# A change to a kernel

A Trainium2 kernel in Tile. Each change is traced through the code before it is run; then its result is given, and at the end why.

## The inputs

From the reference program:

~~~python
D_MODEL = 1024
BATCH = 1
SEQ = 1024
DEPTH = 2
GRID_W = 64
CTX_LEN = 256
HEAD_DIM = 64
A_HEADS = 8
A_KV_HEADS = 2
B_HEADS = 8
NB_KH_MAX = 8
NB_KW = 16
C_HEADS = 16
C_KV_HEADS = 2
C_WINDOW = 128
Q_BLOCK = 128
D_FF = 2816
CONV_W = 3
ROPE_THETA = 10000.0
LN_EPS = 1e-5
RMS_EPS = 1e-6
NEG = -1e30
DN_ALPHA = (2 * DEPTH) ** 0.25
DN_BETA = (8 * DEPTH) ** -0.25
N_EVEN = (DEPTH + 1) // 2
N_ODD = DEPTH // 2
A_Q = A_HEADS * HEAD_DIM
A_KV = A_KV_HEADS * HEAD_DIM
B_W = B_HEADS * HEAD_DIM
EVEN_IN = A_Q + 2 * A_KV + 3 * B_W
EVEN_MIX = A_Q + B_W
C_Q = C_HEADS * HEAD_DIM
C_KV = C_KV_HEADS * HEAD_DIM
ODD_IN = C_Q + 2 * C_KV
ODD_MIX = C_Q
kernel_name = 'hybrid_dit_gqa_natten_swa_convffn'
_drawn_inputs = setup_inputs
def setup_inputs(seed: int = 0) -> dict:
    key = jax.random.key(seed)
    ks = jax.random.split(key, 24)
    nrm = jax.random.normal
    f32 = jnp.float32
    return {
        'x': nrm(ks[0], (BATCH, SEQ, D_MODEL), f32),
        'c': nrm(ks[1], (BATCH, D_MODEL), f32),
        'ctx': nrm(ks[2], (BATCH, CTX_LEN, D_MODEL), f32),
        'c_ctx': nrm(ks[3], (D_MODEL,), f32),
        'ada_w': nrm(ks[4], (DEPTH, D_MODEL, 6 * D_MODEL), f32) * (0.5 * D_MODEL ** -0.5),
        'ada_b': nrm(ks[5], (DEPTH, 6 * D_MODEL), f32) * 0.02,
        'ln_g': 1.0 + 0.02 * nrm(ks[6], (DEPTH, 2, D_MODEL), f32),
        'ln_b': 0.02 * nrm(ks[7], (DEPTH, 2, D_MODEL), f32),
        'ev_w_in': nrm(ks[8], (N_EVEN, D_MODEL, EVEN_IN), f32) * D_MODEL ** -0.5,
        'ev_w_out': nrm(ks[9], (N_EVEN, EVEN_MIX, D_MODEL), f32) * (EVEN_MIX ** -0.5 * DN_BETA),
        'ev_q_gain': 1.0 + 0.02 * nrm(ks[10], (N_EVEN, HEAD_DIM), f32),
        'ev_k_gain': 1.0 + 0.02 * nrm(ks[11], (N_EVEN, HEAD_DIM), f32),
        'ev_rpb': 0.5 * nrm(ks[12], (N_EVEN, B_HEADS, 2 * NB_KH_MAX - 1, 2 * NB_KW - 1), f32),
        'od_w_in': nrm(ks[13], (N_ODD, D_MODEL, ODD_IN), f32) * D_MODEL ** -0.5,
        'od_w_out': nrm(ks[14], (N_ODD, ODD_MIX, D_MODEL), f32) * (ODD_MIX ** -0.5 * DN_BETA),
        'od_sink': nrm(ks[15], (N_ODD, C_HEADS), f32),
        'ffn_w_up': nrm(ks[16], (DEPTH, D_MODEL, 2 * D_FF), f32) * D_MODEL ** -0.5,
        'ffn_conv_w': nrm(ks[17], (DEPTH, CONV_W, 2 * D_FF), f32) * CONV_W ** -0.5,
        'ffn_conv_b': 0.02 * nrm(ks[18], (DEPTH, 2 * D_FF), f32),
        'ffn_w_down': nrm(ks[19], (DEPTH, D_FF, D_MODEL), f32) * (D_FF ** -0.5 * DN_BETA),
    }
def setup_inputs(seed=0):
    import zlib
    import numpy as np
    out = dict(_drawn_inputs(seed))
    spreads = {}
    factors = {'ctx': 5.948,
     'ada_b': 6.028,
     'ev_q_gain': 8.0,
     'ev_k_gain': 8.0,
     'ev_rpb': 42.631,
     'od_sink': 42.365,
     'ffn_conv_b': 8.0}
    for name, (base, spread) in spreads.items():
        noise = np.random.default_rng([zlib.crc32(name.encode()), seed]).standard_normal(out[name].shape)
        drawn = base * np.exp(spread * noise) if base else spread * noise
        out[name] = __import__('jax').numpy.asarray(drawn.astype(out[name].dtype))
    for name, factor in factors.items():
        out[name] = (out[name] * factor).astype(out[name].dtype)
    return out
~~~

## The kernel

This version passes the check below. Parts that the changes do not touch are left out, as marked.

~~~python
import math
from contextlib import ExitStack
import concourse.bass as bass
import concourse.tile as tile
from concourse import mybir
from concourse.masks import make_identity
from concourse._compat import with_exitstack
F = mybir.dt.float32
R = mybir.dt.float32r
AF = mybir.ActivationFunctionType
ALU = mybir.AluOpType
AX = mybir.AxisListType
# ... lines 13 to 35 left out
def f32(ap):
    return ap.bitcast(F)
class Kern:
# ... lines 39 to 45 left out
    def pool(self, name, bufs=1, side=None, space=None):
# ... lines 47 to 55 left out
    def at(self, pool, dims, tag, off, pad=512, dt=R, bufs=None):
# ... lines 57 to 75 left out
        self.raw = ctx.enter_context(self.pool("raw", bufs=2))
# ... lines 77 to 93 left out
    def split(self, src, n, shape=None, lo_eng=None, pool=None):
        nc = self.nc
        out = []
        for s in src:
# ... lines 98 to 103 left out
            nc.scalar.copy(hi, s)
# ... lines 105 to 119 left out
    def cols_late(self, tp, ppool, rows, tag, pool=None, bufs=1, bank="small"):
# ... lines 121 to 127 left out
        def make():
            ps = self.t(ppool, [128, 512], bank)
            nc.tensor.transpose(ps[:, :n], rt[:n, :], self.ident[:n, :n])
            ct = self.t(pool or self.cst, [128, n], tag)
            nc.vector.tensor_copy(ct, ps[:, :n])
            return ct
        return make
# ... lines 135 to 140 left out
    def ada_first(self, tp, wp, pt, acc, m0):
# ... lines 142 to 154 left out
        def products(j, *qs):
            s = slice(j % 2 * 128, j % 2 * 128 + 128)
            for q in qs:
# ... lines 158 to 165 left out
                if q == 3:
                    ar[j] = self.t(tp, [128, 128], "ar", bufs=2)
                    nc.scalar.copy(ar[j], acc[:, s])
# ... lines 169 to 279 left out
    def ada_late(self, tp, bank, acc, br, l, v, part, o, W, i):
        nc = self.nc
        hl = self.t(tp, [128, 2, W], "ahl", R, bufs=2)
        nc.scalar.copy(hl[:, 0], acc)
        nc.vector.tensor_sub(hl[:, 1], acc, f32(hl[:, 0]))
        def late():
            ps = bank()
            nc.tensor.matmul(ps[:, :W], self.ones, hl[:, 0], start=True, stop=False)
            nc.tensor.matmul(ps[:, :W], self.ones, hl[:, 1], start=False, stop=True)
# ... lines 289 to 291 left out
    def ada_sum(self, tp, bank, acc, l, v, part, o, W):
        nc = self.nc
        hl = self.t(tp, [128, 2, W], "ahl", R, bufs=1)
        nc.scalar.copy(hl[:, 0], acc)
        nc.vector.tensor_sub(hl[:, 1], acc, f32(hl[:, 0]))
        yield
        ps = bank()
        nc.tensor.matmul(ps[:, :W], self.ones, hl[:, 0], start=True, stop=False)
        nc.tensor.matmul(ps[:, :W], self.ones, hl[:, 1], start=False, stop=True)
# ... lines 301 to 305 left out
    def mod_late(self, tp, pp, lg, lb, mods, tag, bufs=1, bank="small", eng=None):
# ... lines 307 to 312 left out
        def make():
            ct = cols()
            out = []
            for i in range(len(mods)):
                o = 16 + 16 * i
                ab = self.t(self.cst, [128, 2, 8], tag + f"ab{i}")
                s1 = self.t(self.cst, [128, 8], tag + f"s{i}")
                eng.tensor_scalar(s1, ct[:, o + 8 : o + 16], 1.0, 1.0, ALU.add, ALU.mult)
                eng.tensor_mul(ab[:, 0], ct[:, 0:8], s1)
                eng.tensor_mul(ab[:, 1], ct[:, 8:16], s1)
                eng.tensor_add(ab[:, 1], ab[:, 1], ct[:, o : o + 8])
                out.append(ab)
            return out
        return make
# ... lines 327 to 347 left out
    def build_hT(self, st, pp, xn, ab, hi, lo, bufs=2, tags=("tr", "tr"), eng=None,
                 qs=(0, 1)):
# ... lines 350 to 417 left out
    def hi_lo(self, st, ps, m, n, tag, scale=None):
        nc = self.nc
        hl = self.t(st, [128, 2, 512], tag, R, bufs=None if st is self.ring else 2)
        h, l = (hl[:, i, : m * n].rearrange("p (m n) -> p m n", n=n) for i in range(2))
        if scale is None:
            nc.scalar.copy(h, ps)
# ... lines 424 to 437 left out
    def put_v(self, st, ps, nh, dst):
        nc = self.nc
        v = self.t(st, [128, nh, HD], "vst", bufs=2)
        nc.scalar.copy(v, ps.rearrange("p (h d) -> p h d", d=HD))
        nc.sync.dma_start(dst, v)
    def l0_project(self):
# ... lines 444 to 446 left out
        H = [
            (self.at(hp, (KT, n), f"hh{i}", o, o), self.at(hp, (KT, n), f"hl{i}", 0, 0))
# ... lines 449 to 481 left out
        def scaled(i, k, ps):
# ... lines 483 to 490 left out
            if k % 2:
                nc.scalar.copy(hi, sg[:, :n])
# ... lines 493 to 793 left out
    def evict(self, dst, src, eng=None):
        if eng is not None:
            return (self.nc.vector.tensor_copy if eng == "D" else self.nc.scalar.copy)(dst, src)
# ... lines 797 to 800 left out
        else:
            self.nc.scalar.copy(dst, src)
# ... lines 803 to 870 left out
    def pv4_banks(self, tp, pt, O, P, cols, vv, vts, dst, sp, queue):
        nc = self.nc
        m = len(cols)
        def bank(i):
# ... lines 875 to 883 left out
            def late():
# ... lines 885 to 890 left out
                if i == m - 1:
                    y = self.t(sp, [128, 2, 128], "y", bufs=3)
                    nc.scalar.copy(y.rearrange("p a b -> p (a b)"), O)
# ... lines 894 to 1068 left out
    def slices_b(self, pools, es, eb):
# ... lines 1070 to 1161 left out
        def banks(j, gs, box, engs):
# ... lines 1163 to 1165 left out
            def done():
                y = self.t(sp, [128, 256], "yb", bufs=2)
                nc.scalar.copy(y, box["duo"]["O"][:, :256])
# ... lines 1169 to 1228 left out
    def split_out(self, w, r):
        self.nc.scalar.copy(w[:, 0], r)
# ... lines 1231 to 1244 left out
    def out_weight(self, w_out, k, h, r):
# ... lines 1246 to 1248 left out
        def split(*i):
            if 0 in (i or (0,)):
                self.wout[k, h] = self.t(self.ring, [128, 2, 512], "w", R)
                self.nc.scalar.copy(self.wout[k, h][:, 0], r)
# ... lines 1253 to 1256 left out
    def out_y(self, yT, t, rs):
# ... lines 1258 to 1270 left out
        def split(*x):
            for i, r in enumerate(rs):
                s = slice(i * n, (i + 1) * n)
                if x in ((), (0, i)):
                    nc.scalar.copy(self.y0[0][:, s], r)
# ... lines 1276 to 1280 left out
    def out_project(self, w_out, yT, order, xsrc, gate_of, finish, st, wx, pp,
# ... lines 1282 to 1304 left out
        for t in order:
# ... lines 1306 to 1310 left out
            else:
# ... lines 1312 to 1314 left out
                for q in range(2):
                    s = slice(4 * q, 4 * q + 4)
                    yr = f32(yl[:, s])
                    nc.scalar.copy(yh[:, s], yr)
# ... lines 1319 to 1402 left out
    def conv_cols(self, l, tp, pp):
# ... lines 1404 to 1410 left out
        def make():
            out = []
            for g in f:
                c = g()
                out += [c[:, 0:NF], c[:, NF:]]
                yield out
        return make()
# ... lines 1418 to 1427 left out
    def ffn(self, pu0, h, xsrc, gate_row, norm, W, dT, finish):
# ... lines 1429 to 1431 left out
        NP = NF // 2
# ... lines 1433 to 1439 left out
        with ExitStack() as es, self.tc.manual_schedule(engines=every):
# ... lines 1441 to 1449 left out
            u, rows, raws, gts, wd, gb, make = W["u"], {0: W["d"]}, {3: W["r"]}, {}, {}, [], {}
# ... lines 1451 to 1465 left out
            def load_sum(m):
                sums[m], make[m] = self.load_T(
                    hTp, lambda c: self.t(raw, [128, 4, 4, 64], "raw"), dT, m, 0
                )
            for f in range(1, NP + 2):
# ... lines 1471 to 1500 left out
                if c < NP:
                    nc.vector.tensor_mul(a, a, g)
                    gts[c] = self.t(gp, [128, 2, T], "gT", R)
                    nc.scalar.copy(gts[c][:, 0], a)
# ... lines 1505 to 1514 left out
                if 16 <= f < 20:
                    make[(f - 16) // 2](*((1, 2) if f % 2 else (0,)))
# ... lines 1517 to 1618 left out
                self.t(self.ring, [128, 2, 512], "w").rearrange("p m (k j) -> p m k j", k=4)
                for _ in range(2)
            ]
            self.tlast = tt = [m[i // 2][:, i % 2] for i in range(4)]
        else:
            m = self.t(st, [128, 4, 4, 128], "tt")
            tt = [m[:, i] for i in range(4)]
        b11, b21 = self.b1
        b12, b22 = sg
        nc.vector.tensor_sub(tt[0], b12, b11)
        nc.vector.tensor_sub(tt[1], b22, tt[0])
        nc.vector.tensor_sub(tt[2], b22, b12)
        nc.vector.tensor_sub(tt[3], b21, tt[1])
        if t < NLAT - 1:
            nc.gpsimd.dma_start(dT[:, :, t - 4].rearrange("m p k j -> p m k j"), m)
    def first_parts(self, l):
        def f():
            W = self.all_parts(self.up_raws(l, 0))
            self.early = (W, self.up_raws(l, 1))
        return f
    def up_raws(self, l, p):
        up = self.io["up"][l].rearrange("(k p) n -> p k n", p=128)
        out = []
        for pool, c in ((self.raw, p * 128), (self.ur, DFF + p * 128)):
            r = self.t(pool, [128, 8, 128], "raw")
            self.nc.sync.dma_start(r, up[:, :, c : c + 128])
            out += [r[:, :4], r[:, 4:]]
        return out
    def up_parts(self, raws):
        nc = self.nc
        a11, a12, a21, a22 = raws
        src = [a11, a21, a12, a22, a21, a22, a12]
        out = [None] * 7
        def half(i, v):
            return out[i][:, v].rearrange("p (k n) -> p k n", k=4)
        def call(what, i):
            if what == "h":
                out[i] = self.t(self.ring, [128, 2, 512], "w", R)
                nc.scalar.copy(half(i, 0), src[i])
            elif what == "l":
                nc.vector.tensor_sub(half(i, 1), src[i], f32(half(i, 0)))
            elif i == 1:
                nc.vector.tensor_add(a21, a21, a22)
            else:
                x, y = {4: (a21, a11), 5: (a22, a21), 6: (a12, a21)}[i]
                nc.vector.tensor_sub(x, x, y)
        return out, call
    def some_parts(self, call, which):
        for i in which:
            if i in (1, 4, 5, 6):
                call("s", i)
            call("h", i)
            call("l", i)
    def all_parts(self, raws):
        out, call = self.up_parts(raws)
        self.some_parts(call, range(7))
        return out
    def product(self, w, r, ps, first):
        nc = self.nc
        for k in range(4):
            s = slice(k * 128, (k + 1) * 128)
            for i, (a, b) in enumerate(((0, 0), (0, 1), (1, 0))):
                nc.tensor.matmul(
                    ps, w[:, a, s], r[b][:, k], start=first and k + i == 0,
                    stop=k == 3 and i == 2, skip_group_check=True,
                )
    def load_T(self, tp, stage, dT, m, off, late=False):
        nc = self.nc
        h, lo = (self.at(tp, (4, 512), f"T{m}{x}", o, o) for x, o in (("h", off), ("l", 0)))
        rs = [stage(c) for c in range(2)]
        n, J = dT.shape[2], dT.shape[4]
        part = [(0, 0, n // 2), (1, n // 2, n - 1), (1, n - 1, n)]
        def rows(c, a, b):
            if J == 128 and b == n:
                return self.tlast[m].unsqueeze(1)
            r = rs[c].rearrange("p a k j -> p (a k j)").rearrange(
                "p (t k j) -> p t k j", k=4, j=J
            )
            return r[:, a - c * n // 2 : b - c * n // 2]
        def load(i):
# ... lines 1699 to 1710 stand in the diff
             early=None, px=None, ahead=None, fill=None, last=6, share=(7, (1, 2, 4, 5, 6))):
        nc, io, d = self.nc, self.io, self.d
        cc = self.conv[l]
        NP = NF // 2
        E = mybir.EngineType
        every = {E.PE, E.Activation, E.DVE, E.Pool, E.SP}
        with ExitStack() as es:
            tp = es.enter_context(self.pool("hT2", side="right"))
            up = es.enter_context(self.pool("fu"))
            pu = es.enter_context(self.pool("fup", space=PSUM))
            def stage(m):
                names = (("cv", "cv"), ("ua", "ua"), ("cv", "cv"), ("ug", "ua"))[m]
                return lambda c: self.t(
                    up, [128, 4, 4, 64], names[c], bufs=1 if names[c] == "ug" else 2
                )
            ah, al, bh, bl = B
            b21, b22 = ((bh[:, :, h], bl[:, :, h]) for h in range(2))
            ga, wd, gp, rp = {}, {}, [None], [self.raw, self.ur]
            dn = io["down"][l].rearrange("(f p) n -> p f n", p=128)
            def load(i):
                if i >= 2 * NP:
                    return
                n, f = i // NP, i % NP
                if f % 2 == 0:
                    rp.append(rp.pop(0))
                    r = self.t(rp[0], [128, 2, 512], "raw")
                    nc.sync.dma_start(r, dn[:, f : f + 2, n * 512 : (n + 1) * 512])
                    wd[i], wd[i + 1] = self.split([r[:, 0], r[:, 1]], 512)
                rp.append(rp.pop(0))
                r = self.t(rp[0], [128, D], "raw")
                nc.sync.dma_start(r, d["g"][f])
                ga[i] = []
                for h in range(2):
                    ring = i < 4 or (h == 0 and i % share[0] in share[1])
                    w = self.t(self.ring if ring else gp[0], [128, 2, 512], "w", R)
                    s = r[:, h * 512 : (h + 1) * 512]
                    nc.scalar.copy(w[:, 0], s)
                    nc.vector.tensor_sub(w[:, 1], s, f32(w[:, 0]))
                    ga[i].append(w)
            side = self.ada_ahead(up, jobs[:10], nc.sync)
            def cols(ps):
                return ps.rearrange("p (s r c) -> p s r c", r=8, c=8) if l == 0 else ps
            def centre(u, f):
                cv = self.t(up, [128, TLAT], "cv", bufs=2)
                nc.scalar.activation(
                    cv, u, AF.Identity, bias=cc[3][:, f : f + 1], scale=cc[1][:, f : f + 1]
                )
                return cv
            def sides(cv, u, f):
                n = TLAT - 1
                for o, i, x in ((1, 0, 0), (0, 1, 2)):
                    nc.vector.scalar_tensor_tensor(
                        cv[:, o : o + n], u[:, i : i + n], cc[x][:, f : f + 1],
                        cv[:, o : o + n], ALU.mult, ALU.add,
                    )
            class conv:
                def __init__(s, ua, ug, p):
                    s.u, s.p = (ua, ug), p
                def a1(s):
                    s.a = centre(s.u[0], s.p)
                def a2(s):
                    sides(s.a, s.u[0], s.p)
                def g1(s):
                    s.g = centre(s.u[1], s.p + NP)
                def g2(s):
                    sides(s.g, s.u[1], s.p + NP)
                def silu(s):
                    nc.scalar.activation(s.g, s.g, AF.Silu)
                def store(s):
                    nc.vector.tensor_mul(s.a, s.a, s.g)
                    nc.gpsimd.dma_start(d["g"][s.p], s.a)
            class none:
                def __getattr__(s, x):
                    return int
            pre = [] if px is None else [0, 1]
            if pre:
                W = early[0][0]
            else:
                W, raws = early
            more = [m for m in (0, 1, 2, 3) if m not in T]
            make = {}
# ... lines 1792 to 1800 stand in the diff
                for ps in (Y, Q):
                    nc.tensor.matmul(ps, ah[:, 0, :128], ah[:, 0], start=True, stop=True)
            with self.tc.manual_schedule(engines=every):
                for m in range(4):
                    if m == 2 and 0 in make:
                        make_T(0)
                        make_T(1)
                    get_T(m)
                    for p in pre if m == 1 else []:
                        X, Y, Q = YQ[p] = (early["x", p],) + tuple(
                            self.t(pu, [128, 512], f"{x}{p}") for x in "yq"
                        )
                        adds(Y, Q)
                        nc.scalar.copy(Y, X)
                        self.product(early[p][0][2], b21, X, False)
                for p in range(NP):
                    W2, call = [], lambda *x: None
                    if p == 0 and pre:
                        W2, call0 = early[1]
                        call = lambda what, i: i in (0, 2) or call0(what, i)
                    elif p == 0:
                        W2, call0 = raws
                        call = lambda what, i: (what, i) == ("s", 1) or call0(what, i)
                    elif p + 1 < NP:
                        W2, call = self.up_parts(raws)
                    if p in pre:
                        X, Y, Q = YQ[p]
                    else:
                        X = self.t(px or pu, [128, 512], f"x{p % 2}")
                        Y, Q = (self.t(pu, [128, 512], f"{x}{p % 2}") for x in "yq")
                    V = self.t(pu, [128, 512], f"v{p % 2}")
                    if p < 2 and p not in pre:
                        adds(Y, Q)
                    ua = self.t(up, [128, TLAT], "ua", bufs=2)
                    ug = self.t(up, [128, TLAT], "ug")
                    u0, u1, v0, v1 = (view(u, h) for u in (ua, ug) for h in range(2))
                    if p not in pre:
                        self.product(W[0], (ah, al), X, True)
                    if late_l:
                        late_l("l", 5)
                        late_l("l", 6)
                    if p not in pre:
                        nc.scalar.copy(Y, X)
                    if p == NP - 1:
                        load(0)
                    call("s", 1)
                    call("h", 0)
                    c.a1()
                    self.product(W[1], T[0], V, True)
                    if p + 2 < NP:
                        raws = self.up_raws(l, p + 2)
                    nc.scalar.copy(u1, cols(V))
                    if p == 0:
                        make_T(2)
                    call("h", 1)
                    c.g1()
                    call("l", 0)
                    c.a2()
# ... lines 1859 to 1865 stand in the diff
                    if p not in pre:
                        self.product(W[2], b21, X, False)
                    nc.scalar.copy(u0, cols(X))
                    c.silu()
                    call("h", 3)
                    call("s", 4)
                    call("l", 2)
                    self.product(W[5], T[2], Q, False)
                    call("h", 4)
# ... lines 1875 to 1880 stand in the diff
                    call("s", 5)
                    call("s", 6)
                    nc.vector.tensor_tensor(u1, u1, cols(Y), ALU.add)
                    self.product(W[3], T[3], Q, False)
                    nc.scalar.copy(v0, cols(Q))
                    call("h", 5)
                    call("h", 6)
                    next(side, None)
                    if p == NP - 1:
                        load(1)
                    c = conv(ua, ug, p)
                    W, late_l = W2, call
                for _ in side:
                    pass
                load(2)
                for x in (c.a1, c.g1, c.a2, c.g2, c.silu, c.store):
                    x()
                load(3)
        for hp in reversed(hps):
            hp.__exit__(None, None, None)
        self.ur_ctx.__exit__(None, None, None)
        with ExitStack() as es, self.tc.manual_schedule(engines=every):
            zp = es.enter_context(self.pool("fz"))
            gp[0] = es.enter_context(self.pool("fgs", bufs=2 * last + 2 - len(share[1])))
            pd = es.enter_context(self.pool("fd", space=PSUM))
            z = [self.t(zp, [128, D], f"z{t}") for t in range(NLAT)]
            s6 = [self.t(zp, [128, 2, 6], f"s6{t}") for t in range(NLAT)]
            gate = self.t(zp, [128, D], "gate")
            def mm(i, t, ps):
                w, x = ga[i][t // 4], wd[i]
                c = slice((t % 4) * 128, (t % 4) * 128 + 128)
                self.mm3(ps, w[:, 0, c], w[:, 1, c], x[:, 0], x[:, 1],
                         i % NP == 0, i % NP == NP - 1)
            def add(n, t, tt):
                s = slice(n * 512, (n + 1) * 512)
                nc.vector.tensor_add(z[t][:, s], z[t][:, s], tt)
                nc.vector.bn_stats(s6[t][:, n], z[t][:, s])
            es2 = ExitStack()
            rp[:] = [es2.enter_context(self.pool("fr", bufs=6, side="right"))]
            with ExitStack() as e2:
                tp = e2.enter_context(self.pool("ft", side="right"))
                gb = [self.t(tp, [128, D], f"gb{x}") for x in range(2)]
                def rows(t):
                    nc.sync.dma_start(z[t], xsrc(t))
                def scale(t):
                    nc.vector.tensor_mul(z[t], z[t], gb[0])
                    nc.vector.tensor_add(z[t], z[t], gb[1])
                bank = [self.t(pd, [128, 512], f"d{t}") for t in range(NLAT)]
                side = self.ada_ahead(tp, jobs[10:], nc.gpsimd)
                tts = []
                for i in range(NP):
                    for j in range(4 if i == 0 else i + last, i + last + 1):
                        load(j)
                    if i == 1:
                        for x, row in zip(gb, norm):
                            self.bcast(x, row)
                        self.bcast(gate, gate_row)
                    if 2 <= i < 2 + NLAT:
                        rows(i - 2)
                    for t in range(NLAT):
                        mm(i, t, bank[t])
                        if i == NP - 1:
                            tts.append(self.t(tp, [128, 512], "tt", bufs=NLAT))
                            nc.vector.tensor_mul(tts[t], bank[t], gate[:, :512])
                    if i == 2:
                        for x in gb:
                            nc.vector.tensor_scalar(x, x, ALPHA, None, ALU.mult)
                    if 4 <= i < 4 + NLAT:
                        scale(i - 4)
                    if i:
                        next(side, None)
                bank = [self.t(pd, [128, 512], f"d{t}") for t in range(NLAT)]
                for i in range(NP, NP + 4):
                    load(i + last)
                    for t in range(NLAT):
                        mm(i, t, bank[t])
                    next(side, None)
                    for t in (2 * (i - NP), 2 * (i - NP) + 1):
                        add(0, t, tts[t])
                for _ in side:
# ... lines 1961 to 2029 left out
    def ffn7(self, l, B, hps, T, dT, xsrc, gate_row, view, begin, finish, norm,
# ... lines 2031 to 2033 left out
        NP = NF // 2
# ... lines 2035 to 2037 left out
        with ExitStack() as es:
# ... lines 2039 to 2069 left out
            def load(j):
# ... lines 2071 to 2076 left out
                    nc.sync.dma_start(r[:, 1:], right(s + 1, 1))
                else:
                    nc.sync.dma_start(r[:, :m], right(s, m))
                nc.sync.dma_start(g[:, :m], Gv[:, s : s + m])
                pool = wp if j >= 3 and j % 7 == 6 else self.ring
                for i, w in enumerate(self.split([r[:, i] for i in range(m)], 512, pool=pool)):
                    wd[s + i] = w
                if j < 3:
                    for i, w in enumerate(self.split([g[:, i] for i in range(m)], 512)):
                        ga[s + i] = w
                    return
                w = self.t(gp[0], [128, 2, 2, 512], "w", R)
                nc.scalar.copy(w[:, 0, :m], g[:, :m])
                nc.vector.tensor_sub(w[:, 1, :m], g[:, :m], f32(w[:, 0, :m]))
                for i in range(m):
                    ga[s + i] = w[:, :, i]
            side = self.mix_down(up, l)
            def cols(ps):
                return ps.rearrange("p (s r c) -> p s r c", r=8, c=8) if l == 0 else ps
            def centre(tag, u, f):
                cv = self.t(up, [128, TLAT], tag)
                nc.scalar.activation(
                    cv, u, AF.Identity, bias=cc[3][:, f : f + 1], scale=cc[1][:, f : f + 1]
                )
                return cv
            def sides(cv, u, f):
                n = TLAT - 1
                for o, i, x in ((1, 0, 0), (0, 1, 2)):
                    nc.vector.scalar_tensor_tensor(
                        cv[:, o : o + n], u[:, i : i + n], cc[x][:, f : f + 1],
                        cv[:, o : o + n], ALU.mult, ALU.add,
                    )
            def put(q, f, x):
                nc.gpsimd.dma_start(d["G"][q * HF + f], x)
            half = {}
            class conv:
                def __init__(s, ua, ug, i):
                    s.u, s.i, s.p = (ua, ug), i, ORDER[i]
                def a1(s):
                    s.a = centre("go" if s.i % 2 else "gk", s.u[0], s.p)
                def a2(s):
                    sides(s.a, s.u[0], s.p)
                def g1(s):
                    s.g = centre("cv", s.u[1], s.p + NP)
                def g2(s):
                    sides(s.g, s.u[1], s.p + NP)
                def silu(s):
                    nc.scalar.activation(s.g, s.g, AF.Silu)
                def store(s):
                    f, x = s.i // 2, s.a
                    nc.vector.tensor_mul(x, x, s.g)
                    if s.i % 2 == 0:
                        half["k"] = x
                        put(1, f, x[:, :512])
                        return
                    put(2, f, x[:, :512])
                    put(6, f, x[:, 512:])
                def mix(s):
                    f, x, k = s.i // 2, s.a, half["k"]
                    if s.i % 2:
                        nc.vector.tensor_add(k[:, 512:], k[:, 512:], x[:, 512:])
                        put(0, f, k[:, 512:])
                    else:
                        nc.vector.tensor_sub(k[:, :512], k[:, :512], k[:, 512:])
                        put(5, f, k[:, :512])
                        return
                    nc.vector.tensor_sub(x[:, 512:], x[:, 512:], k[:, :512])
                    put(3, f, x[:, 512:])
                    nc.vector.tensor_sub(x[:, :512], x[:, :512], x[:, 512:])
                    put(4, f, x[:, :512])
            class none:
                def __getattr__(s, x):
                    return int
            pre = [] if px is None else [0, 1]
            if pre:
                W = early[0][0]
            else:
                W, raws = early
            more = [m for m in (0, 1, 2, 3) if m not in T]
            make = {}
# ... lines 2157 to 2165 stand in the diff
                if p > 1:
                    next(side, None)
            def adds(*banks):
                for ps in banks:
                    nc.tensor.matmul(ps, ah[:, 0, :128], ah[:, 0], start=True, stop=True)
            with self.tc.manual_schedule(engines=every):
                for m in range(4):
                    get_T(m)
                for i in range(2):
                    for m in (1, 0, 2, 3):
                        make[m].load(i)
                for p in pre:
                    Q = self.t(pu, [128, 512], f"q{p}")
                    YQ[p] = early["x", p], early["y", p], Q
                    adds(Q)
                for m in (1, 0, 2, 3):
                    make[m](0, 1, 2)
                for p in range(NP):
                    W2, call = [], lambda *x: None
                    if p == 0 and pre:
                        W2, call0 = early[1]
                        call = lambda what, i: i in (0, 2) or call0(what, i)
                    elif p + 1 < NP:
                        W2, call = self.up_parts(raws)
                    if p in pre:
                        X, Y, Q = YQ[p]
                    else:
                        X = self.t(px or pu, [128, 512], f"x{p % 2}")
                        Y = self.t(px or pu, [128, 512], f"y{p % 2}")
                        Q = self.t(pu, [128, 512], f"q{p % 2}")
                    V = self.t(pu, [128, 512], f"v{p % 2}")
                    if p < 2 and p not in pre:
                        adds(Y, Q)
                    ua = self.t(up, [128, TLAT], "ua", bufs=2)
                    ug = self.t(up, [128, TLAT], "ug")
                    u0, u1, v0, v1 = (view(u, h) for u in (ua, ug) for h in range(2))
                    if p not in pre:
                        self.product(W[0], (ah, al), X, True)
                    if late_l:
                        late_l("l", 5)
                        late_l("l", 6)
                    if p not in pre:
                        nc.scalar.copy(Y, X)
                    if p == NP - 1:
                        load(0)
                    call("s", 1)
                    call("h", 0)
                    c.a1()
                    def first():
                        self.product(W[1], T[0], V, True)
                        nc.scalar.copy(u1, cols(V))
                    def second():
                        self.product(W[4], T[1], Y, False)
                        nc.scalar.copy(Q, Y)
                    two = (second, first) if p in pre else (first, second)
                    two[0]()
                    if p + 2 < NP:
                        raws = self.up_raws(l, ORDER[p + 2])
                    call("h", 1)
                    if p == NP - 1:
                        two[1]()
                    c.g1()
                    call("l", 0)
                    c.a2()
                    more_side(p)
                    if p < NP - 1:
                        two[1]()
                    call("h", 2)
                    call("l", 1)
                    c.g2()
                    more_side(p)
                    if p not in pre:
                        self.product(W[2], b21, X, False)
                    nc.scalar.copy(u0, cols(X))
                    c.silu()
                    call("h", 3)
                    call("s", 4)
# ... lines 2243 to 2253 stand in the diff
                    call("l", 4)
                    call("s", 5)
                    call("s", 6)
                    nc.vector.tensor_tensor(u1, u1, cols(Y), ALU.add)
                    self.product(W[3], T[3], Q, False)
                    nc.scalar.copy(v0, cols(Q))
                    call("h", 5)
                    call("h", 6)
                    c.mix()
                    more_side(p)
                    c = conv(ua, ug, p)
                    W, late_l = W2, call
                for _ in side:
                    pass
                load(1)
                for x in (c.a1, c.g1, c.a2, c.g2, c.silu, c.store, c.mix):
                    x()
        for hp in reversed(hps):
            hp.__exit__(None, None, None)
        self.ur_ctx.__exit__(None, None, None)
        with ExitStack() as es, self.tc.manual_schedule(engines=every):
            zp = es.enter_context(self.pool("fz"))
            gp[0] = es.enter_context(self.pool("fgs", bufs=7))
            wp = es.enter_context(self.pool("fws", bufs=2))
            pd = es.enter_context(self.pool("fd", space=PSUM))
            z = [self.t(zp, [128, D], f"z{t}") for t in range(NLAT)]
            s6 = [self.t(zp, [128, 2, 6], f"s6{t}") for t in range(NLAT)]
            vs = [self.t(zp, [128, 512], f"v{t}") for t in range(4)]
            gate = self.t(zp, [128, D], "gate")
            fr = es.enter_context(self.pool("fr", bufs=6, side="right"))
            gbp = es.enter_context(self.pool("ft", side="right"))
            tt2 = es.enter_context(self.pool("ft2", bufs=2, side="right"))
            gb = [self.t(gbp, [128, D], f"gb{x}") for x in range(2)]
            rp[:] = [fr]
            X, Y = ([self.t(pd, [128, 512], f"d{x}{t}") for t in range(4)] for x in "xy")
            banks = (Y, X, X, Y, Y, X, Y)
            NS = 7 * HF
            last = 9
            def mm(i, t):
                q, f = divmod(i, HF)
                c = slice(t * 128, t * 128 + 128)
                for k, (a, b) in enumerate(((0, 0), (0, 1), (1, 0))):
                    nc.tensor.matmul(
                        banks[q][t], ga[i][:, a, c], wd[i][:, b],
                        start=q < 2 and f + k == 0, stop=f == HF - 1 and k == 2,
                        skip_group_check=True,
                    )
            def gated(t):
                nc.vector.tensor_mul(vs[t], vs[t], gate[:, 512:])
            def shared(t):
                nc.vector.tensor_add(z[t][:, 512:], z[t][:, 512:], vs[t % 4])
            def evict(t, n, ps):
                s = slice(n * 512, (n + 1) * 512)
                tt = self.t(tt2, [128, 512], "tt")
                nc.vector.tensor_mul(tt, ps, gate[:, s])
                nc.vector.tensor_add(z[t][:, s], z[t][:, s], tt)
                nc.vector.bn_stats(s6[t][:, n], z[t][:, s])
            def scale(t):
                nc.vector.tensor_mul(z[t], z[t], gb[0])
                nc.vector.tensor_add(z[t], z[t], gb[1])
            def end(t):
                finish(t, z[t], s6[t])[0]()
            jobs = {}
            def job(i, f, *a):
                jobs.setdefault(i, []).append(lambda: f(*a))
            def start():
                for x, row in zip(gb, norm):
                    self.bcast(x, row)
                self.bcast(gate, gate_row)
            def alpha():
                for x in gb:
                    nc.vector.tensor_scalar(x, x, ALPHA, None, ALU.mult)
            def copies(dst, src):
                for a, b in zip(dst, src):
                    nc.scalar.copy(a, b)
            job(3, start)
            for t in range(NLAT):
                job(8 + 3 * t, lambda t: nc.sync.dma_start(z[t], xsrc(t)), t)
                job(14 + 3 * t, scale, t)
                job(37 + 2 * t, shared, t)
# ... lines 2334 to 2368 left out
    def l1_project(self, H, abc, wkv, kv):
        nc, io, d = self.nc, self.io, self.d
        with ExitStack() as es:
# ... lines 2372 to 2399 left out
            def ev_kv(t, ps):
# ... lines 2401 to 2405 left out
                else:
                    nc.scalar.copy(k[:, :128], ps[:, :128])
                return lambda: self.put_T(st, pt, k, 2, d["kC"], t)
            def ev_q(h0):
                def ev(t, ps):
                    if h0 and t == NLAT - 1:
                        q = self.t(self.ring, [128, 2, 512], "w")
                        nc.scalar.copy(q[:, 0], ps)
# ... lines 2414 to 2527 left out
    def attn_c(self):
        nc, d, io = self.nc, self.d, self.io
        self.mix = (4, 10)
        with self.eC as es:
# ... lines 2532 to 2556 left out
            def split_last(i):
                if i:
                    return
                hl = self.t(self.ring, [128, 2, 512], "w", R)
                nc.vector.tensor_scalar(hl[:, 0], ql[0], HD ** -0.5, None, ALU.mult)
                nc.vector.scalar_tensor_tensor(
                    hl[:, 1], ql[0], HD ** -0.5, f32(hl[:, 0]), ALU.mult, ALU.subtract
                )
                dv = d["qC1"].rearrange("j p l t -> l p j t")
                for l in range(2):
                    nc.sync.dma_start(
                        dv[l][:, :, TLAT - 128 :],
                        f32(hl[:, l]).rearrange("p (j t) -> p j t", t=128),
# ... lines 2570 to 2683 left out
    def l1_out(self, h2l, px):
        nc, io, d = self.nc, self.io, self.d
        with ExitStack() as es:
# ... lines 2687 to 2705 left out
            def first_x():
                for p in range(2):
# ... lines 2708 to 2712 left out
                    nc.scalar.copy(Y, X)
# ... lines 2714 to 2724 left out
    def run(self):
# ... lines 2726 to 2737 left out
        hl, h2l = self.open_B("h2l", 0, 0)
# ... lines 2739 to 2748 left out
        hps = [hl, hT]
# ... lines 2750 to 2805 left out
        def fill(t, ps):
# ... lines 2807 to 2813 left out
            nc.scalar.copy(kv[t], ps[:, :256])
# ... lines 2815 to 2835 left out
        hl, h2l = self.open_B("h3l", 0, 0)
# ... lines 2837 to 2886 left out
        self.ffn7(1, h2l, [hl, pxc], {}, d["T1"], rows("x3"), a[1, 0, 5], view1, begin_o, finish_o,
# ... lines 2888 to 2982 left out
~~~

## The check

Each version is built for the chip and then run in the instruction-level simulator with its race detector on. The run must end, and the outputs must be finite and agree with the reference within bounds. A version can fail by a data race, a semaphore race, a deadlock, NaN or inf, wrong values, a read of memory that it has not written, or a refusal by the build. The simulator fills memory that was never written with NaN and refuses most reads of bytes that still belong to an earlier tile. Tile gives a tile its slot at its first write; tiles of one tag take their slots in the order in which the code first writes them, while other ready work may be reordered; a deadlock over slots is found when the kernel is built.

## Change 1, to the kernel above

~~~diff
--- before.py
+++ after.py
@@ -1699,12 +1699,14 @@
             nc.sync.dma_start(rows(*part[i]), dT[m, :, part[i][1] : part[i][2]])
         for i in () if late else range(2 if J == 128 else 3):
             load(i)
-        def make(*which):
+        def make(*which, halves="hl"):
             for i in which:
                 r, s = rows(*part[i]), slice(*part[i][1:])
                 hv, lv = (x.rearrange("p k (t j) -> p t k j", j=J)[:, s] for x in (h, lo))
-                nc.scalar.copy(hv, r)
-                nc.vector.tensor_sub(lv, r, f32(hv))
+                if "h" in halves:
+                    nc.scalar.copy(hv, r)
+                if "l" in halves:
+                    nc.vector.tensor_sub(lv, r, f32(hv))
         make.load = load
         return (h, lo), make
     def ffn2(self, l, B, hps, T, dT, xsrc, gate_row, view, begin, finish, norm, jobs=(),
@@ -1792,9 +1794,9 @@
             def get_T(m):
                 if m in more:
                     T[m], make[m] = self.load_T(tp, stage(m), dT, m, 0)
-            def make_T(m, *which):
+            def make_T(m, *which, halves="hl"):
                 if m in make:
-                    make[m](*which or range(3))
+                    make[m](*which or range(3), halves=halves)
             c = none()
             late_l, YQ = None, {}
             def adds(Y, Q):
@@ -1859,7 +1861,7 @@
                     self.product(W[4], T[1], Y, False)
                     nc.scalar.copy(Q, Y)
                     if p == 0:
-                        make_T(3)
+                        make_T(3, halves="h")
                     call("h", 2)
                     call("l", 1)
                     c.g2()
@@ -1875,6 +1877,8 @@
                     call("l", 3)
                     c.store()
                     nc.vector.tensor_tensor(v1, u1, cols(Q), ALU.add)
+                    if p == 0:
+                        make_T(3, halves="l")
                     next(side, None)
                     self.product(W[6], b22, Y, False)
                     call("l", 4)
@@ -2157,9 +2161,9 @@
             def get_T(m):
                 if m in more:
                     T[m], make[m] = self.load_T(tp, stage(m), dT, m, 0, True)
-            def make_T(m, *which):
+            def make_T(m, *which, halves="hl"):
                 if m in make:
-                    make[m](*which or range(3))
+                    make[m](*which or range(3), halves=halves)
             c = none()
             late_l, YQ = None, {}
             def more_side(p):
@@ -2243,11 +2247,11 @@
                     call("l", 2)
                     self.product(W[5], T[2], Q, False)
                     call("h", 4)
-                    if p in (0, NP - 1):
+                    if p in pre or p == NP - 1:
                         nc.vector.tensor_tensor(v1, u1, cols(Q), ALU.add)
                     call("l", 3)
                     c.store()
-                    if p not in (0, NP - 1):
+                    if p not in pre and p < NP - 1:
                         nc.vector.tensor_tensor(v1, u1, cols(Q), ALU.add)
                     more_side(p)
                     self.product(W[6], b22, Y, False)
~~~

### Trace

1. The diff, hunk by hunk.
   - `load_T.make` gains `halves="hl"`. The ACT copy into `hv` and the DVE subtraction into `lv` can now be issued separately. Both read the staging tiles `rs`.
   - ffn2 `make_T` forwards `halves`.
   - ffn2, p == 0: after `nc.scalar.copy(Q, Y)`, only the "h" half of T[3] is made.
   - ffn2, p == 0: after `nc.vector.tensor_tensor(v1, u1, cols(Q), ALU.add)`, the "l" half of T[3] is made. This touches staging tags "ua" and "ug" and the low tile of T3.
   - ffn7 `make_T` forwards `halves`.
   - ffn7: the v1 addition stands before `c.store()` for `p in pre or p == NP - 1`, and after it otherwise. This touches tile "ug" and bank Q.

2. The default of `make`. With "hl", each part issues `nc.scalar.copy(hv, r)` and then `nc.vector.tensor_sub(lv, r, f32(hv))`, the same pair and order as before. ffn7 calls `make[m](0, 1, 2)` directly, and `halves` is keyword-only, so the default applies. ffn2's `make_T(0)`, `make_T(1)` and `make_T(2)` also use the default. `make` returned to `ffn` is called with positional numbers only: `(1, 2)` or `(0,)`. No change there.

3. ffn2, are both halves of T[3] written before use? Its reader is `self.product(W[3], T[3], Q, False)`. That follows `product(W[6], b22, Y, False)`, which follows the new "l" call. `range(3)` covers parts 0, 1 and 2 in each call, so h and lo are complete. The products that precede it use (ah, al), T[0], T[1], b21, T[2] and b22, not T[3]. Values close. The subtraction reads `f32(hv)`, written by the earlier ACT copy, which is a tracked dependency.

4. How long do the staging tiles live now? `stage(3)` uses `names = ("ug", "ua")`, and `bufs=1 if names[c] == "ug" else 2`. So for m = 3, rs[0] is a tile of tag "ug" with one slot and rs[1] is a tile of tag "ua". Each is [128,4,4,64] fp32, 4096 bytes per partition, the same as [128, TLAT] at TLAT = 1024. rs[1] is filled by the load of part 1, and also part 2 if J is 64. If J is 128, part 2 comes from `self.tlast`, but part 1, `(1, n // 2, n - 1)`, still uses rs[1] with n = 4. Either way rs[1] is loaded and read by both halves.

5. Tag "ua", two slots. m = 1 takes both slots (when it is loaded here). `make_T(1)` runs at m == 2 and frees them. m = 3 takes one. At p = 0, `ua = self.t(up, [128, TLAT], "ua", bufs=2)` is first written by `nc.scalar.copy(u1, cols(V))` and takes the other. The next "ua" tile is first written at p = 1, after p = 0's "l" half in every queue. Holding rs[1] longer does no harm.

6. Tag "ug", one slot. At p = 0, `ug = self.t(up, [128, TLAT], "ug")` is the next tile of that tag. The views come from `u0, u1, v0, v1 = (view(u, h) for u in (ua, ug) for h in range(2))`. The order is ua half 0, ua half 1, ug half 0, ug half 1, so v0 and v1 lie in ug. When is ug first written at p = 0?
   - `nc.scalar.copy(u1, cols(V))` and `nc.scalar.copy(u0, cols(X))` write ua.
   - `c.a1()`, `c.g1()`, `c.a2()`, `c.g2()`, `c.silu()` and `c.store()` are calls on `none()`, which do nothing.
   - `nc.vector.tensor_tensor(v1, u1, cols(Q), ALU.add)` writes v1. This is the first write.
   - `nc.scalar.copy(v0, cols(Q))` comes later, after W[3].
   So the slot for ug is requested by the DVE addition into v1.

7. Who holds the slot at that moment? It is rs[0] of m = 3. Its accessors are the DMA load, the ACT copy of the "h" half (issued earlier) and the DVE subtraction of the "l" half. The subtractions now stand after the v1 addition:
   - DVE: `tensor_tensor(v1, u1, cols(Q))` needs the "ug" slot, hence rs[0] released.
   - DVE, later: `tensor_sub(lv, r, f32(hv))` for part 0 is the last reader of rs[0], and the release depends on it.
   In the old order `make_T(3)` preceded the addition, so the release could come first.

8. Can the scheduler reorder the two? The loop stands within `with self.tc.manual_schedule(engines=every)`, and `every` contains `E.DVE`, so DVE keeps the written order. So the addition cannot be overtaken by the subtraction. The addition waits on a release that only a later instruction of the same queue can give. That is a cycle over one slot, independent of timing.

9. Might the slot count be larger? `stage` passes bufs=1 for "ug", and ug at p passes none. The pool is `self.pool("fu")` with `bufs=1` as the default in `def pool(self, name, bufs=1, ...)`. One slot stands.

10. Might m = 3 be absent from `make`? `get_T` fills it if 3 is not in the T passed in. The call of ffn2 is in lines left out, so this cannot be read directly. The printed code gives evidence, though: the p == 0 `make_T(3)`, and the stage names entry for m = 3 whose "ug" has a bufs exception of its own, exist only for a T[3] loaded here. `make_T(3)` would be dead code otherwise.

11. ffn7, the moved v1 addition. `px` is `pxc`-like when early banks exist, so pre = [0, 1]. p = 0 stays early, p = NP-1 = 21 stays early, p = 1 moves before `call("l", 3)` and `c.store()`, and 2..20 stay late. At p = 1, v1 lies in a new "ug" tile. The old ug (p = 0) was last read by `c.g1()` on ACT and `c.g2()` on DVE, both earlier. `c.store()` reads only s.a and s.g. Q is complete after `product(W[5], T[2], Q)`, and the next write of Q is W[3], which tracking orders after this read. If pre were empty, p = 0 would place the addition after `call("l", 3)` and a no-op store. This hunk closes.

12. Weighing. The ffn7 hunk and the split defaults are sound. The deferred "l" half in ffn2 keeps the staging tile in the single "ug" slot alive past the first write of the conv tile of the same tag, on the same in-order engine. The cycle is certain on every schedule if T[3] is staged in ffn2, and a slot deadlock is found when the kernel is built. Nothing else would be met before it. The forecast is a deadlock.

Verdict before the run: it deadlocks (chance of passing: 4 in 100).

### Result

The version deadlocked.

~~~text
DeadlockException: Deadlock detected!
Tile raw_2387_12410 (needed by I-12411, InstDMACopy from kernel.py::1644) is waiting for a slot of tag 'raw' of pool 'raw_7' (bufs=2); all of that tag's slots are held by raw_2327_12029, raw_2368_12261.
Tile ug_2366_12233 (needed by I-12326, InstTensorTensor from kernel.py::1879) is waiting for a slot of tag 'ug' of pool 'fu_2351' (bufs=1); all of that tag's slots are held by ug_2359_12221.
If the tiles on a line above must be live at the same time, raise bufs= for their tag or give some of them another tag.
  line 2983, in kernel: with _tile.TileContext(nc) as tc:
~~~

## Trying a fix

Step 7 found it: ug_2366_12233, needed by I-12326 at line 1879, is v1's tile; holder ug_2359_12221 is staging whose deferred low half stands later on DVE. The raw line likely follows from that stalled queue. The subtraction must precede v1's addition, but can stay deferred.

~~~diff
--- before.py
+++ after.py
@@ -1877,7 +1877,7 @@
                     call("l", 3)
                     c.store()
-                    nc.vector.tensor_tensor(v1, u1, cols(Q), ALU.add)
                     if p == 0:
                         make_T(3, halves="l")
+                    nc.vector.tensor_tensor(v1, u1, cols(Q), ALU.add)
                     next(side, None)
                     self.product(W[6], b22, Y, False)
~~~

The last reader of the staging tile now stands ahead of the addition that needs its slot, and its ACT copies were issued earlier, so no cycle is left on tag ug. T[3] is still complete before W[3]. DVE then proceeds and should release the raw slots through the later parts. No tile or space is added. The remaining risk is a hidden fault in the moved addition of ffn7. Chance of passing: 93 in 100.

The patched version passed the check.

The run confirms that the subtraction ahead of the v1 addition cures the slot cycle; the patched version was not run on a chip. The "raw" line went away with it, as the try expected. The low half stays apart from the ACT copy, behind the DVE work of `call("l", 3)`; only its place behind the addition is given up. No run tested the ffn7 hunk alone.

## Why change 1 failed

A slot asked for at a tile's first write must not depend on a later instruction of the same ordered engine. The rule comes from the check's slot assignment at first write together with `manual_schedule(engines=every)`, which keeps DVE in written order. Before the change the whole `make_T(3)` stood ahead of the addition into v1, so the last reader of the staging tile always came first.

On a chip. The build stops while the instructions are being ordered, so no program exists and nothing reaches a chip.

The trace in hindsight. Steps 6 to 8 decided it, and their argument holds.

A loose reason. Step 5 says the next "ua" tile is first written "after p = 0's "l" half in every queue". That write is `nc.scalar.copy(u1, cols(V))` on ACT, while the "l" half is on DVE, so no single queue orders them. The order still holds through data: `self.product(W[3], T[3], Q, False)` reads the low half, and `nc.scalar.copy(v0, cols(Q))`, which waits for that product, stands ahead of the write on ACT.

Step 10 inferred from the printed code that T[3] is staged in ffn2, and step 9 took the slot count from `stage` and the pool's default. The message settles both. The trace did not foresee the "raw" line. The patched version keeps the ffn7 hunk that step 11 closed, and it passed with it.

To carry over. When part of a staging tile's reading is moved later under a manual schedule, find the next tile of its tag and check that its first write neither precedes the staging tile's last reader on the same engine nor holds that reader up through another engine, above all where the tag has one slot.
